# A change to a kernel

A Trainium2 kernel in Tile for eight cores. Each change is traced through the code before it is run; then its result is given, and at the end why.

## The inputs

From the reference program:

~~~python
D_MODEL = 1024
BATCH = 1
SEQ = 256
DEPTH = 1
CHUNK = 64
D_MIX = D_MODEL
D_CONV = D_MIX // 2
D_LRU = D_MIX - D_CONV
CONV_GROUPS = 8
LRU_HEADS = 8
LRU_HEAD_DIM = D_LRU // LRU_HEADS
SHORT_CONV_WIDTH = 3
LRU_CONV_WIDTH = 4
LRU_C = 8.0
IN_COLS = 3 * D_CONV + 2 * D_LRU
N_EXPERTS = 32
TOP_K = 4
D_EXPERT = D_MODEL
SWIGLU_LIMIT = 7.0
SWIGLU_ALPHA = 1.702
EXPERT_BLOCK = 256
LN_EPS = 1e-5
DEEPNORM_ALPHA = (2.0 * DEPTH) ** 0.25
DEEPNORM_BETA = (8.0 * DEPTH) ** -0.25
kernel_name = "hybrid_conv_rglru_moe_deepnorm"
_drawn_inputs = setup_float32
def setup_float32(seed: int = 0) -> dict:
    key = jax.random.key(0)
    ks = jax.random.split(key, 22)
    f32 = jnp.float32
    nrm = lambda k, shape, s: jax.random.normal(k, shape, f32) * s
    u = jax.random.uniform(ks[11], (DEPTH, D_LRU), f32, minval=0.9, maxval=0.999)
    s = u ** (1.0 / LRU_C)
    lru_lambda = jnp.log(s) - jnp.log1p(-s)
    return {
        "x": nrm(ks[0], (BATCH, SEQ, D_MODEL), 1.0),
        "w_in": nrm(ks[1], (DEPTH, D_MODEL, IN_COLS), D_MODEL ** -0.5),
        "conv_w": nrm(ks[2], (DEPTH, SHORT_CONV_WIDTH, D_CONV), SHORT_CONV_WIDTH ** -0.5),
        "lru_conv_w": nrm(ks[3], (DEPTH, LRU_CONV_WIDTH, D_LRU), LRU_CONV_WIDTH ** -0.5),
        "lru_conv_b": nrm(ks[4], (DEPTH, D_LRU), 0.01),
        "w_rgate": nrm(ks[5], (DEPTH, LRU_HEADS, LRU_HEAD_DIM, LRU_HEAD_DIM), LRU_HEAD_DIM ** -0.5),
        "b_rgate": nrm(ks[6], (DEPTH, D_LRU), 0.01),
        "w_igate": nrm(ks[7], (DEPTH, LRU_HEADS, LRU_HEAD_DIM, LRU_HEAD_DIM), LRU_HEAD_DIM ** -0.5),
        "b_igate": nrm(ks[8], (DEPTH, D_LRU), 0.01),
        "lru_lambda": lru_lambda,
        "w_out": nrm(ks[9], (DEPTH, D_MIX, D_MODEL), D_MIX ** -0.5 * DEEPNORM_BETA),
        "ln1_g": 1.0 + nrm(ks[10], (DEPTH, D_MODEL), 0.02),
        "ln1_b": nrm(ks[12], (DEPTH, D_MODEL), 0.02),
        "w_router": nrm(ks[13], (DEPTH, D_MODEL, N_EXPERTS), D_MODEL ** -0.5),
        "b_router": nrm(ks[14], (DEPTH, N_EXPERTS), 0.01),
        "w_gate_up": nrm(ks[15], (DEPTH, N_EXPERTS, D_MODEL, 2 * D_EXPERT), D_MODEL ** -0.5),
        "b_gate_up": nrm(ks[16], (DEPTH, N_EXPERTS, 2 * D_EXPERT), 0.01),
        "w_down": nrm(ks[17], (DEPTH, N_EXPERTS, D_EXPERT, D_MODEL), D_EXPERT ** -0.5 * DEEPNORM_BETA),
        "b_down": nrm(ks[18], (DEPTH, N_EXPERTS, D_MODEL), 0.01),
        "ln2_g": 1.0 + nrm(ks[19], (DEPTH, D_MODEL), 0.02),
        "ln2_b": nrm(ks[20], (DEPTH, D_MODEL), 0.02),
    }
def setup_float32(seed=0):
    import zlib
    import numpy as np
    out = dict(_drawn_inputs(seed))
    spreads = {}
    factors = {'lru_conv_b': 3.111,
     'b_rgate': 64.0,
     'b_igate': 44.491,
     'b_router': 3.451,
     'b_gate_up': 8.0,
     'b_down': 8.0,
     'ln2_g': 8.054,
     'ln2_b': 8.37}
    for name, (base, spread) in spreads.items():
        noise = np.random.default_rng([zlib.crc32(name.encode()), seed]).standard_normal(out[name].shape)
        drawn = base * np.exp(spread * noise) if base else spread * noise
        out[name] = jnp.asarray(drawn.astype(out[name].dtype))
    for name, factor in factors.items():
        out[name] = (out[name] * factor).astype(out[name].dtype)
    return out
def setup_inputs():
    return {k: jnp.asarray(v).astype(jnp.bfloat16) for k, v in setup_float32(0).items()}
~~~

## The kernel

This version passes the check below.

~~~python
import concourse.bass as bass
from concourse import mybir
from contextlib import ExitStack
BF = mybir.dt.bfloat16
F32 = mybir.dt.float32
I32 = mybir.dt.int32
U32 = mybir.dt.uint32
ALU = mybir.AluOpType
ACTF = mybir.ActivationFunctionType
AX = mybir.AxisListType
SHARD = ("core_a", "core_b", "hbm")
GROUPS = [list(range(8))]
ALPHA = 2.0 ** 0.25
ALPHA_HI = 1.1875
EPS = 1e-5
CAP = 64
def input_shard_spec():
    return {
        "w_in": (None, None, SHARD),
        "conv_w": (None, None, SHARD),
        "lru_conv_w": (None, None, SHARD),
        "lru_conv_b": (None, SHARD),
        "w_rgate": (None, SHARD, None, None),
        "b_rgate": (None, SHARD),
        "w_igate": (None, SHARD, None, None),
        "b_igate": (None, SHARD),
        "lru_lambda": (None, SHARD),
        "w_gate_up": (None, SHARD, None, None),
        "b_gate_up": (None, SHARD, None),
        "w_down": (None, SHARD, None, None),
        "b_down": (None, SHARD, None),
    }
def kernel(tc, ins, outs):
    nc = tc.nc
    pe, dve, act, pool = nc.tensor, nc.vector, nc.scalar, nc.gpsimd
    E = mybir.EngineType
    out = outs[0]
    ins = {k: v[:] for k, v in ins.items()}
    sync = mybir.DependencyInfo(mybir.DependencyClass.Sync, mybir.DependencyReason.DATA)
    with ExitStack() as st:
        sb = st.enter_context(tc.sbuf_pool(name="sb", bufs=1))
        wpool = st.enter_context(tc.sbuf_pool(name="wpool", bufs=27))
        mxs = ExitStack()
        mx = mxs.enter_context(tc.sbuf_pool(name="mx", bufs=1))
        def S(shape, dt=F32, name=None):
            return sb.tile(shape, dt, name=name)
        def X(shape, dt=F32, name=None):
            return mx.tile(shape, dt, name=name)
        pid_sp = nc.sync.partition_id()
        pid_act = nc.scalar.partition_id()
        pid_dve = nc.vector.partition_id()
        x_sb = X([128, 2, 1024], BF, "x_sb")
        nc.sync.dma_start(out=x_sb[:], in_=ins["x"][0].rearrange("(p t) d -> p t d", t=2))
        vrow = X([8, 128], BF, "vrow")
        dve.memset(vrow[:], 0.0)
        ones = S([128, 512], BF, "ones")
        dve.memset(ones[:], 1.0)
        v = S([128, 128], I32, "v")
        pool.iota(v[:], [[1, 128]], base=0, channel_multiplier=-1)
        ident = S([128, 128], BF, "ident")
        dve.tensor_scalar(ident[:], v[:], 0, None, ALU.is_equal)
        win = X([128, 8, 320], BF, "win")
        wsrc = ins["w_in"][0].rearrange("(k p) f -> p k f", p=128)
        vec = S([128, 8], BF, "vec")
        for i in range(2):
            (nc.scalar if i else nc.sync).dma_start(out=win[:, 4 * i:4 * i + 4, :], in_=wsrc[:, 4 * i:4 * i + 4, :])
        nc.scalar.dma_start(out=vrow[0:4, 64:128], in_=ins["lru_conv_w"][0])
        nc.scalar.dma_start(out=vrow[7:8, 64:128], in_=ins["lru_lambda"])
        nc.sync.dma_start(out=vrow[0:3, 0:64], in_=ins["conv_w"][0])
        pool.dma_start(out=vrow[4:5, 64:128], in_=ins["lru_conv_b"])
        pool.dma_start(out=vrow[5:6, 64:128], in_=ins["b_rgate"])
        pool.dma_start(out=vrow[6:7, 64:128], in_=ins["b_igate"])
        wrg = X([128, 64], BF, "wrg")
        wig = X([128, 64], BF, "wig")
        pool.dma_start(out=wrg[64:128, :], in_=ins["w_rgate"][0, 0])
        pool.dma_start(out=wig[64:128, :], in_=ins["w_igate"][0, 0])
        wo = X([128, 1024], BF, "wo")
        wosrc = ins["w_out"][0]
        for h in range(2):
            nc.sync.dma_start(out=wo[64 * h:64 * h + 64, :], in_=wosrc[bass.ds(pid_sp * 64 + 512 * h, 64), :])
        wrt = S([128, 8, 32], BF, "wrt")
        pool.dma_start(out=wrt[:].rearrange("p (j c) e -> p j (c e)", c=2), in_=ins["w_router"][0].rearrange("(j p c) e -> p j (c e)", p=128, c=2))
        brt = S([32, 32], BF, "brt")
        pool.dma_start(out=brt[:], in_=ins["b_router"].broadcast_to([32, 32]))
        gbr = S([4, 4, 256], BF, "gbr")
        for i, nm in enumerate(("ln1_g", "ln1_b", "ln2_g", "ln2_b")):
            pool.dma_start(out=gbr[:, i, :], in_=ins[nm][0].rearrange("(j c) -> j c", j=4))
        bgu = S([4, 2048], BF, "bgu")
        pool.dma_start(out=bgu[:], in_=ins["b_gate_up"][0])
        bdn = S([4, 1024], BF, "bdn")
        pool.dma_start(out=bdn[:], in_=ins["b_down"][0])
        iota64 = S([128, 64], BF, "iota64")
        pool.iota(iota64[:], [[1, 64]], base=0, channel_multiplier=0, allow_small_or_imprecise_dtypes=True)
        iota32 = iota64[0:32, 0:32]
        ve = S([4, 256], I32, "ve")
        pool.iota(ve[:], [[1, 4], [0, 64]], base=0, channel_multiplier=-1)
        vj = S([4, 128], I32, "vj")
        pool.iota(vj[:], [[0, 2], [1, 4], [0, 16]], base=0, channel_multiplier=-1)
        wq = []
        def wload(shape, src, after=None, depth=3):
            t = wpool.tile(shape, BF, name="wt", tag="wt")
            d = nc.sync.dma_start(out=t[:], in_=src)
            if len(wq) >= depth:
                tc.add_manual_dep(d.ins, wq[-depth].ins.name, sync, reason="stream depth")
            if after is not None:
                tc.add_manual_dep(d.ins, after.ins.name, sync, reason="send first")
            wq.append(d)
            return t
        gsrc = ins["w_gate_up"][0].rearrange("e (k p) f -> e k p f", p=128)
        dsrc = ins["w_down"][0].rearrange("e (k p) f -> e p k f", p=128)
        wg_t = {}
        wd_t = {}
        jobs = [("g", e, k) for e in range(4) for k in range(8)] + [("d", c, e) for c in range(4) for e in range(4)][:-2] + [("l", 2, 0, 4), ("l", 2, 4, 4), ("l", 3, 0, 4), ("l", 3, 4, 2), ("l", 3, 6, 2)]
        last = {}
        def stream(n, after=None, depth=3):
            for i in range(min(n, len(jobs))):
                kind, a, b, *n = jobs.pop(0)
                if kind == "g":
                    wg_t[a, b] = wload([128, 2048], gsrc[a, b], after if i == 0 else None, depth)
                elif kind == "l":
                    t = wload([128, n[0], 256], dsrc[a, :, b:b + n[0], 768:1024], None, depth)
                    for k in range(n[0]):
                        last[a, b + k] = t[:, k, :]
                else:
                    wd_t[a, b] = wload([128, 8, 256], dsrc[b, :, :, 256 * a:256 * a + 256], after if i == 0 else None, depth)
        stream(3)
        eps_t = S([128, 1], F32, "eps_t")
        dve.memset(eps_t[:], EPS)
        upper = S([128, 128], BF, "upper")
        va = S([128, 128], I32, "va")
        Mf = S([128, 128], F32, "Mf")
        selt = S([128, 2, 32], BF, "selt")
        eoh = S([4, 256], BF, "eoh")
        selj = S([4, 128], BF, "selj")
        sel2 = [selt[:, jj, :] for jj in range(2)]
        pool.tensor_scalar(eoh[:], ve[:], 0, None, ALU.is_equal)
        pool.tensor_scalar(selj[:], vj[:], 0, None, ALU.is_equal)
        def consts():
            dve.tensor_scalar(upper[:], v[:], 0, None, ALU.is_gt)
            dve.tensor_scalar(va[:], v[:], 15, None, ALU.bitwise_and)
            dve.memset(Mf[:], 0.0)
            dve.memset(selt[:], 0.0)
            for t in range(2):
                r = slice(64 * t, 64 * t + 64)
                dve.tensor_scalar(Mf[r, r], va[r, r], 0, 1.0 / 1024, ALU.is_equal, ALU.mult)
                dve.tensor_scalar(selt[:, t, 16 * t:16 * t + 16], va[:, 16 * t:16 * t + 16], 0, None, ALU.is_equal)
        res = S([128, 2, 1024], BF, "res")
        pool.memset(res[:], 0.0)
        warm = S([1, 2], F32, "warm")
        dve.memset(warm[:], 1.0)
        act.activation(warm[:, 0:1], warm[:, 1:2], ACTF.Exp)
        H = slice(64, 128)
        L = slice(0, 64)
        xT = X([128, 8, 256], BF, "xT")
        mixf = X([128, 256], F32, "mixf")
        mixh = X([128, 256], BF, "mixh")
        mixl = X([128, 256], BF, "mixl")
        selx = S([128, 2, 2, 32], BF, "selx")
        gb4 = S([128, 4, 256], BF, "gb4")
        vh = S([128, 2], F32, "vh")
        snd = X([64, 8, 256], BF, "snd")
        rcv = X([64, 8, 256], BF, "rcv")
        NS = 1
        zs = X([128, 2, NS, 1024], BF, "zs")
        zr = X([128, 2, NS, 1024], BF, "zr")
        x1A = S([128, 2, 1024], BF, "x1A")
        own = S([128, 2, 2, 4], BF, "own")
        cst = ExitStack()
        cc = cst.enter_context(tc.collective(replica_groups=GROUPS, shared_outs=[rcv[:], zr[:], x1A[:], own[:]], sems=4))
        with tc.psum_pool(name="psA", bufs=1) as ps, tc.manual_schedule(engines={E.PE, E.DVE, E.Activation}):
            wu = ps.tile([128, 512], F32, name="wu")
            def spin(n):
                for _ in range(n):
                    pe.matmul(wu[:], lhsT=ones[:, 0:128], rhs=ones[:], start=True, stop=True)
            dve.memset(snd[:], 0.0)
            dve.memset(selx[:], 0.0)
            consts()
            spin(8)
            tps = []
            for kk in range(2):
                tp = ps.tile([128, 4, 2, 128], BF, name="tp", tag="tp", bufs=2)
                for j in range(4):
                    for t in range(2):
                        k = 4 * kk + j
                        pe.transpose(tp[:, j, t, :], x_sb[:, t, 128 * k:128 * k + 128], ident[:])
                tps.append(tp)
            for kk in range(2):
                o = xT[:, 4 * kk:4 * kk + 4, :].rearrange("d k (p t) -> d k t p", t=2)
                (dve.tensor_copy if kk == 0 else act.copy)(o, tps[kk][:])
            pA = ps.tile([128, 256], F32, name="pA")
            pB = ps.tile([128, 256], F32, name="pB")
            pC = ps.tile([128, 256], F32, name="pC")
            pR = ps.tile([128, 2, 256], F32, name="pR")
            for i, c in enumerate((ALPHA_HI, ALPHA - ALPHA_HI)):
                for jj in range(2):
                    act.activation(selx[:, i, jj, 16 * jj:16 * jj + 16], ident[:, bass.ds(pid_act * 16, 16)], ACTF.Copy, scale=c)
            tv = ps.tile([128, 8], BF, name="tv")
            pe.transpose(tv[:], vrow[:], ident[0:8, 0:8])
            dve.tensor_copy(out=vec[:], in_=tv[:])
            lam = vec[H, 7:8]
            sp = S([128, 4], F32, "sp")
            dve.tensor_copy(out=sp[H, 3:4], in_=lam)
            dve.scalar_tensor_tensor(sp[H, 0:1], sp[H, 3:4], -1.0, lam, ALU.mult, ALU.max)
            act.activation(sp[H, 1:2], sp[H, 0:1], ACTF.Exp, scale=-1.0)
            act.activation(sp[H, 1:2], sp[H, 1:2], ACTF.Ln, bias=1.0)
            vf = S([128, 8], F32, "vf")
            dve.tensor_copy(out=vf[H, 0:5], in_=vec[H, 0:5])
            act.activation(warm[:, 0:1], sp[64:65, 1:2], ACTF.Tanh, scale=0.0)
            dve.tensor_scalar(vh[H, :], vec[H, 5:7], 0.5, None, ALU.mult)
            for n, p in enumerate((pA, pB, pC)):
                w = min(128, 320 - 128 * n)
                for k in range(8):
                    pe.matmul(p[0:w, :], lhsT=win[:, k, 128 * n:128 * n + w], rhs=xT[:, k, :], start=k == 0, stop=k == 7)
                for i in range(w // 64):
                    plast = dve.tensor_copy(out=snd[:, bass.ds((pid_dve * 5 + (2 * n + i)) % 8, 1), :],
                                            in_=p[64 * i:64 * i + 64, :].unsqueeze(1))
            inc = cc.remote_dma_broadcast_einops(rcv[:], snd[:], remote_sem=cc.sems[0], rearrange="R P S F -> S P R F")
            cc.wait_inc(cc.sems[0], inc, acquire=[rcv[:]])
            stream(9, plast)
            def sect(s, pid):
                return rcv[:, bass.ds(((pid + 8 * s) * 13) // 64, 1), :]
            cB = X([128, 256], BF, "cB")
            cC = X([128, 256], BF, "cC")
            rX = X([128, 256], BF, "rX")
            rG = X([128, 256], BF, "rG")
            ch = X([128, 256], F32, "ch")
            dve.tensor_copy(out=rX[H, :].unsqueeze(1), in_=sect(3, pid_dve))
            act.copy(rG[H, :].unsqueeze(1), sect(4, pid_act))
            dve.tensor_copy(out=cC[L, :].unsqueeze(1), in_=sect(1, pid_dve))
            dve.tensor_copy(out=cB[L, :].unsqueeze(1), in_=sect(0, pid_dve))
            u = X([128, 256], F32, "u")
            ub = X([128, 256], BF, "ub")
            thr = X([128, 2, 256], F32, "thr")
            av = X([128, 256], F32, "av")
            tl = X([128, 256], F32, "tl")
            a2 = X([128, 256], F32, "a2")
            iu = X([128, 256], F32, "iu")
            hh = X([128, 256], F32, "hh")
            x2 = X([128, 256], F32, "x2")
            yc = X([128, 256], F32, "yc")
            nsp4 = S([128, 1], F32, "nsp4")
            psp4 = S([128, 1], F32, "psp4")
            dve.tensor_scalar(u[H, :], rX[H, :], vf[H, 3:4], vf[H, 4:5], ALU.mult, ALU.add)
            for s in (1, 2, 3):
                dve.scalar_tensor_tensor(u[H, s:], rX[H, :256 - s], vf[H, 3 - s:4 - s], u[H, s:], ALU.mult, ALU.add)
            act.activation(x2[H, :], rG[H, :], ACTF.Square)
            act.copy(ub[H, :], u[H, :])
            act.copy(ch[L, :].unsqueeze(1), sect(2, pid_act))
            pe.matmul(pR[H, 0, :], lhsT=wrg[H, :], rhs=ub[H, :], start=True, stop=True)
            pe.matmul(pR[H, 1, :], lhsT=wig[H, :], rhs=ub[H, :], start=True, stop=True)
            spin(24)
            dve.tensor_scalar(sp[H, 2:3], sp[H, 3:4], -1.0, 0.0, ALU.mult, ALU.max)
            dve.tensor_tensor(sp[H, 2:3], sp[H, 2:3], sp[H, 1:2], ALU.add)
            dve.tensor_scalar(nsp4[H], sp[H, 2:3], -4.0, None, ALU.mult)
            dve.tensor_scalar(psp4[H], sp[H, 2:3], 4.0, None, ALU.mult)
            pool.tensor_scalar(x2[H, :], x2[H, :], 0.044715, 1.0, ALU.mult, ALU.add)
            pool.tensor_tensor(x2[H, :], x2[H, :], rG[H, :], ALU.mult)
            act.activation(x2[H, :], x2[H, :], ACTF.Tanh, scale=0.7978845608028654)
            act.activation(thr[H, 0, :], pR[H, 0, :], ACTF.Tanh, bias=vh[H, 0:1], scale=0.5)
            act.activation(av[H, :], thr[H, 0, :], ACTF.Exp, bias=nsp4[H], scale=nsp4[H])
            act.activation(tl[H, :], thr[H, 0, :], ACTF.Tanh, bias=psp4[H], scale=psp4[H])
            act.activation(thr[H, 1, :], pR[H, 1, :], ACTF.Tanh, bias=vh[H, 1:2], scale=0.5)
            dve.tensor_copy(out=vf[L, 0:3], in_=vec[L, 0:3])
            dve.tensor_tensor(ch[L, :], ch[L, :], cC[L, :], ALU.mult)
            dve.tensor_scalar(yc[L, :], ch[L, :], vf[L, 2:3], None, ALU.mult)
            dve.tensor_tensor(a2[H, :], av[H, :], av[H, :], ALU.mult)
            dve.scalar_tensor_tensor(tl[H, :], a2[H, :], 1.0, tl[H, :], ALU.add, ALU.mult)
            act.activation(tl[H, :], tl[H, :], ACTF.Sqrt)
            dve.scalar_tensor_tensor(iu[H, :], thr[H, 1, :], 1.0, u[H, :], ALU.add, ALU.mult)
            for s in (1, 2):
                dve.scalar_tensor_tensor(yc[L, s:], ch[L, :256 - s], vf[L, 2 - s:3 - s], yc[L, s:], ALU.mult, ALU.add)
            dve.tensor_tensor(mixf[L, :], yc[L, :], cB[L, :], ALU.mult)
            dve.scalar_tensor_tensor(iu[H, :], iu[H, :], 0.5, tl[H, :], ALU.mult, ALU.mult)
            dve.tensor_tensor_scan(hh[H, :], av[H, :], iu[H, :], 0.0, ALU.mult, ALU.add)
            dve.scalar_tensor_tensor(x2[H, :], x2[H, :], 1.0, rG[H, :], ALU.add, ALU.mult)
            dve.scalar_tensor_tensor(mixf[H, :], x2[H, :], 0.5, hh[H, :], ALU.mult, ALU.mult)
            act.copy(mixh[:], mixf[:])
            dve.tensor_tensor(mixl[:], mixf[:], mixh[:], ALU.subtract)
        with tc.psum_pool(name="psB", bufs=1) as ps, tc.manual_schedule(engines={E.PE, E.DVE, E.Activation}):
            zp = [ps.tile([128, 512], F32, name=f"zp{i}") for i in range(4)]
            for t in range(2):
                for h in range(2):
                    for i, m in enumerate((mixh, mixl)):
                        pe.matmul(zp[2 * t + h][:], lhsT=m[:].rearrange("p (a t) -> p t a", t=2)[:, t, :], rhs=wo[:, 512 * h:512 * h + 512],
                                  start=i == 0, stop=i == 1)
            for t in range(2):
                for h in range(2):
                    zlast = (act.copy if h else dve.tensor_copy)(zs[:, t, 0, 512 * h:512 * h + 512], zp[2 * t + h][:])
            if NS == 2:
                for t in range(2):
                    for h in range(2):
                        dve.tensor_tensor(zs[:, t, 1, 512 * h:512 * h + 512], zp[2 * t + h][:], zs[:, t, 0, 512 * h:512 * h + 512], ALU.subtract)
            for h in range(2):
                gp = ps.tile([128, 2, 256], F32, name="gp", tag="gp", bufs=2)
                pe.matmul(gp[:].rearrange("p i c -> p (i c)"), lhsT=selj[:], rhs=gbr[:, 2 * h:2 * h + 2, :].rearrange("p i c -> p (i c)"), start=True, stop=True)
                act.copy(gb4[:, 2 * h:2 * h + 2, :], gp[:])
        inc = cc.remote_dma_broadcast_einops(zr[:].rearrange("p t n f -> p (t n f)"), zs[:].rearrange("p t n f -> p (t n f)"),
                                             remote_sem=cc.sems[1], rearrange="R (S q) f -> S (R q) f")
        cc.wait_inc(cc.sems[1], inc, acquire=[zr[:]])
        stream(3, zlast)
        def own_start(zz, rh, rl):
            for z in zz:
                pe.matmul(z[:], lhsT=ident[:], rhs=rh, start=True, stop=False)
                pe.matmul(z[:], lhsT=ident[:], rhs=rl, start=False, stop=False)
        def own_add(zz, j, src, sel, start=False, stop=True):
            jp, jj = divmod(j, 2)
            for z in zz:
                for t in range(2):
                    g = 32 * (2 * t + jp)
                    pe.matmul(z[g:g + 32, :], lhsT=sel[jj], rhs=src[:, t, :], start=start, stop=stop and jj == 1, tile_position=(0, g))
        def layer_norm(pst, zz, gi, bi, dst, tag):
            z = S([128, 256], F32, "z" + tag)
            zq = S([128, 256], F32, "zq" + tag)
            s = S([128, 2], F32, "s" + tag)
            mv = S([128, 4], F32, "mv" + tag)
            dve.tensor_scalar(z[:], zz[0][:], 1.0, 0.0, ALU.mult, ALU.add, accum_out=s[:, 0:1])
            act.activation(zq[:], zz[1][:], ACTF.Square, accum_out=s[:, 1:2])
            for p in pst:
                pe.matmul(p[:], lhsT=Mf[:], rhs=s[:], start=True, stop=True)
            dve.scalar_tensor_tensor(mv[:, 2:3], pst[0][:, 0:1], pst[0][:, 0:1], eps_t[:], ALU.mult, ALU.subtract, reverse1=True)
            act.activation(mv[:, 3:4], pst[1][:, 1:2], ACTF.Sqrt, bias=mv[:, 2:3])
            dve.scalar_tensor_tensor(z[:], z[:], pst[0][:, 0:1], gb4[:, gi, :], ALU.subtract, ALU.mult)
            dve.reciprocal(mv[:, 3:4], mv[:, 3:4])
            dve.scalar_tensor_tensor(dst, z[:], mv[:, 3:4], gb4[:, bi, :], ALU.mult, ALU.add)
        x1f = S([128, 256], F32, "x1f")
        x1h = S([128, 256], BF, "x1h")
        x1l = S([128, 256], BF, "x1l")
        x1T = S([128, 4, 4, 2, 16], BF, "x1T")
        route = S([32, 8, 2, 4], BF, "route")
        xg = S([128, 8, 4 * CAP], BF, "xg")
        GT = S([128, 2, 2, 128], BF, "GT")
        gT = S([4, 2, 128], BF, "gT")
        posm = S([128, 2, 4], F32, "posm")
        gh = S([128, 2, 4], F32, "gh")
        P = S([128, 2, 4, CAP], BF, "P")
        G = S([128, 2, 4, CAP], BF, "G")
        def build_pg(P, G):
            for t in range(2):
                dve.tensor_tensor(P[:, t], iota64.unsqueeze(1).broadcast_to([128, 4, CAP]),
                                  posm[:, t, :].unsqueeze(2).broadcast_to([128, 4, CAP]), ALU.is_equal)
            for t in range(2):
                dve.tensor_tensor(G[:, t], P[:, t], gh[:, t, :].unsqueeze(2).broadcast_to([128, 4, CAP]), ALU.mult)
        def gather(ps, P, xg, tag="pg"):
            for k in range(8):
                pg = ps.tile([128, 4 * CAP], F32, name="pg", tag=tag, bufs=2)
                for t in range(2):
                    pe.matmul(pg[:], lhsT=x1A[:, t, 128 * k:128 * k + 128], rhs=P[:, t].rearrange("p j s -> p (j s)"), start=t == 0, stop=t == 1)
                (dve.tensor_copy if k % 2 else act.copy)(xg[:, k, :], pg[:])
        def transpose_g(ps, G, GT, tag="ptr"):
            ptr = ps.tile([128, 2, 2, 128], BF, name="ptr", tag=tag, bufs=2 if tag == "Y" else None)
            for pr in range(2):
                for t in range(2):
                    pe.transpose(ptr[:, pr, t, :], G[:, t, 2 * pr:2 * pr + 2, :].rearrange("p j s -> p (j s)"), ident[:])
            act.copy(GT[:], ptr[:])
        with tc.psum_pool(name="psC", bufs=1) as ps:
            zz = [ps.tile([128, 256], F32, name=f"zz{i}") for i in range(2)]
            for j in range(4):
                for i in range(2):
                    own_add(zz, j, x_sb[:, :, 256 * j:256 * j + 256], [selx[:, i, jj, :] for jj in range(2)], j % 2 == 0 and i == 0, False)
            for j in range(4):
                own_add(zz, j, zr[:, :, 0, 256 * j:256 * j + 256], sel2)
            layer_norm([ps.tile([128, 2], F32, name=f"pst{i}", tag="sm", bufs=2) for i in range(2)], zz, 0, 1, x1f[:], "1")
            xlast = act.copy(x1h[:], x1f[:])
            act.activation(warm[:, 0:1], x1h[0:1, 0:1], ACTF.Exp)
            dve.tensor_tensor(x1l[:], x1f[:], x1h[:], ALU.subtract)
            i1 = cc.remote_dma_broadcast_einops(
                x1A[:].rearrange_multi_partition("(R q) t (j c) -> R q t j c", R=8, j=4),
                x1h[:].rearrange_multi_partition("(t j q) c -> t j q c", t=2, j=4),
                remote_sem=cc.sems[2], repeat="R t j q c -> S R q t j c")
            stream(2, xlast)
            ptx = ps.tile([128, 2, 2, 128], BF, name="ptx")
            for i, m in enumerate((x1h, x1l)):
                for c2 in range(2):
                    pe.transpose(ptx[:, c2, i, :], m[:].rearrange("r (p c) -> r c p", c=2)[:, c2, :], ident[:])
            dve.tensor_copy(out=x1T[:].rearrange("p n j t q -> p n t j q"), in_=ptx[:].rearrange("p c i (t j q) -> p (c i) t j q", t=2, j=4))
            pl = ps.tile([32, 32], F32, name="pl", tag="sm", bufs=2)
            for k in range(8):
                for i in range(2):
                    pe.matmul(pl[:], lhsT=x1T[:, 2 * (k % 2) + i, k // 2].rearrange("p t q -> p (t q)"), rhs=wrt[:, k, :],
                              start=k == 0 and i == 0, stop=k == 7 and i == 1)
            lg = S([32, 32], F32, "lg")
            m8 = S([32, 8], F32, "m8")
            ix = S([32, 8], U32, "ix")
            ixf = S([32, 8], F32, "ixf")
            nm = S([32, 1], F32, "nm")
            ex = S([32, 32], F32, "ex")
            eq = S([32, 32, 4], BF, "eq")
            sl = S([32, 32], F32, "sl")
            den = S([32, 1], F32, "den")
            dve.tensor_tensor(lg[:], pl[:], brt[:], ALU.add)
            dve.max(m8[:], lg[:])
            dve.tensor_scalar(nm[:], m8[:, 0:1], -1.0, None, ALU.mult)
            act.activation(ex[:], lg[:], ACTF.Exp, bias=nm[:])
            dve.max_index(ix[:], m8[:], lg[:])
            dve.tensor_copy(out=ixf[:], in_=ix[:])
            dve.tensor_tensor(eq[:], iota32.unsqueeze(2).broadcast_to([32, 32, 4]), ixf[:, 0:4].unsqueeze(1).broadcast_to([32, 32, 4]), ALU.is_equal)
            dve.tensor_reduce(sl[:], eq[:], AX.X, ALU.add)
            dve.scalar_tensor_tensor(ex[:], ex[:], 1.0, sl[:], ALU.mult, ALU.mult, accum_out=den[:])
            dve.tensor_copy(out=route[:, :, 0, :], in_=sl[:].rearrange("p (s j) -> p s j", j=4))
            dve.reciprocal(den[:], den[:])
            rlast = dve.tensor_scalar(route[:, :, 1, :], ex[:].rearrange("p (s j) -> p s j", j=4), den[:], None, ALU.mult)
            i2 = cc.remote_dma_broadcast_einops(
                own[:].rearrange_multi_partition("(R q) t a j -> R q t (a j)", R=8),
                route[:].rearrange_multi_partition("(t q) S a j -> t q S (a j)", t=2),
                remote_sem=cc.sems[3], rearrange="R t q S f -> S R q t f")
            cc.wait_inc(cc.sems[2], i1, acquire=[x1A[:]])
            cc.wait_inc(cc.sems[3], i2, acquire=[own[:]])
            cst.close()
            stream(len(jobs), rlast, 8)
            pp = ps.tile([128, 2, 4], F32, name="pp", tag="sm", bufs=2)
            pe.matmul(pp[:, 0, :], lhsT=upper, rhs=own[:, 0, 0, :], start=True, stop=True)
            pe.matmul(pp[:, 1, :], lhsT=upper, rhs=own[:, 1, 0, :], start=True, stop=False)
            pe.matmul(pp[:, 1, :], lhsT=ones[:, 0:128], rhs=own[:, 0, 0, :], start=False, stop=True)
            dve.tensor_scalar(posm[:], own[:, :, 0, :], -1000.0, 1000.0, ALU.mult, ALU.add)
            dve.tensor_scalar(gh[:], own[:, :, 1, :], 0.5, None, ALU.mult)
            dve.tensor_tensor(posm[:], posm[:], pp[:], ALU.add)
            build_pg(P, G)
            gather(ps, P, xg)
            transpose_g(ps, G, GT)
            Gd = S([128, 2, 4, 2, CAP], BF, "Gd")
            for t in range(2):
                pool.tensor_copy(out=Gd[:, t], in_=G[:, t].unsqueeze(2).broadcast_to([128, 4, 2, CAP]))
            GTd = S([128, 4, 2, 128], BF, "GTd")
            for e in range(0, 4, 2):
                ptd = ps.tile([128, 2, 2, 128], BF, name="ptd", tag="ptr")
                for i in range(2):
                    for t in range(2):
                        pe.transpose(ptd[:, i, t, :], Gd[:, t, e + i].rearrange("p a s -> p (a s)"), ident[:])
                act.copy(GTd[:, e:e + 2], ptd[:])
            ptr2 = ps.tile([128, 2, 128], BF, name="ptr2", tag="ptr")
            for t in range(2):
                pe.transpose(ptr2[0:4, t, :], own[:, t, 1, :], ident[:])
            act.copy(gT[:], ptr2[0:4])
            pcn = ps.tile([128, 4], F32, name="pcn", tag="sm", bufs=2)
            for t in range(2):
                pe.matmul(pcn[:], lhsT=ones[:, 0:128], rhs=own[:, t, 0, :], start=t == 0, stop=t == 1)
            cmx = S([128, 1], F32, "cmx")
            dve.tensor_reduce(cmx[:], pcn[:], AX.X, ALU.max)
            cmi = S([128, 1], I32, "cmi")
            dve.tensor_scalar(cmx[:], cmx[:], 1.0, -1.0, ALU.max, ALU.add)
            dve.tensor_copy(out=cmi[:], in_=cmx[:])
            dve.tensor_scalar(cmi[:], cmi[:], 6, 2, ALU.arith_shift_right, ALU.logical_shift_left)
        ryh = S([128, 256], BF, "ryh")
        ryl = S([128, 256], BF, "ryl")
        act.activation(ryh[:], x1f[:], ACTF.Copy, scale=ALPHA)
        dve.scalar_tensor_tensor(ryl[:], x1f[:], ALPHA, ryh[:], ALU.mult, ALU.subtract)
        mxs.close()
        def up_mm(ps, e, xg, wt, tags=("hg", "hl")):
            hg = ps.tile([128, 8, CAP], F32, name="hg", tag=tags[0], bufs=2)
            hl = ps.tile([128, 8, CAP], F32, name="hl", tag=tags[1], bufs=2)
            for m in range(16):
                h = (hg, hl)[m // 8]
                pe.matmul(h[:, m % 8, :], lhsT=bgu[:, 128 * m:128 * m + 128], rhs=eoh[:, 64 * e:64 * e + 64], start=m % 8 == 0, stop=False)
            for k in range(8):
                w = wt(k)
                for m in range(16):
                    h = (hg, hl)[m // 8]
                    pe.matmul(h[:, m % 8, :], lhsT=w[:, 128 * m:128 * m + 128], rhs=xg[:, k, CAP * e:CAP * e + CAP],
                              start=False, stop=k == 7 and m % 8 == 7)
            return hg, hl
        def up_act(tmp, e, hg, hl, actT):
            gg = tmp.tile([128, 8, CAP], F32, name="gg", tag="gg")
            th = tmp.tile([128, 8, CAP], F32, name="th", tag="th")
            ll = tmp.tile([128, 8, CAP], F32, name="ll", tag="ll")
            dve.tensor_scalar(gg[:], hg[:], 7.0, None, ALU.min)
            act.activation(th[:], gg[:], ACTF.Tanh, scale=0.851)
            dve.tensor_scalar(ll[:], hl[:], 7.0, -7.0, ALU.min, ALU.max)
            dve.scalar_tensor_tensor(gg[:], th[:], 1.0, gg[:], ALU.add, ALU.mult)
            dve.scalar_tensor_tensor(actT[:, e], ll[:], 1.0, gg[:], ALU.add, ALU.mult)
        def down_pair(ps, tmp, pr, actT, wt):
            Y = ps.tile([128, 256], F32, name="Y", tag="Y", bufs=2)
            es = (2 * pr, 2 * pr + 1)
            w = {e: wt(e) for e in es}
            for e, k in [(e, k) for k in range(8) for e in es]:
                o = 64 * (e % 2)
                pe.matmul(Y[o:o + 64, :], lhsT=actT[:, e, k, :], rhs=w[e][:, k, :], start=k == 0, stop=k == 7)
            yt = tmp.tile([128, 256], BF, name="yt", tag=f"yt{pr}", bufs=2)
            (dve.tensor_copy if pr else act.copy)(yt[:], Y[:])
            return yt
        ex = st.enter_context(tc.sbuf_pool(name="ex", bufs=1))
        actT = S([128, 4, 8, CAP], BF, "actT")
        ysA = ex.tile([128, 3, 2, 256], BF, name="ysA")
        ysB = ex.tile([128, 2, 256], BF, name="ysB")
        rcA = ex.tile([128, 3, 2, 256], BF, name="rcA")
        rcB = ex.tile([128, 2, 256], BF, name="rcB")
        actS = ex.tile([64, 2, 128], BF, name="actS")
        AK = ex.tile([128, 2, 2, 128], BF, name="AK")
        fin = ex.tile([128, 256], BF, name="fin")
        finA = [ex.tile([128, 512], BF, name=f"finA{g}") for g in range(4)]
        with tc.psum_pool(name="psD", bufs=1) as ps, tc.sbuf_pool(name="tmp", bufs=1) as tmp, tc.manual_schedule(engines={E.PE, E.DVE, E.Activation}):
            for e in range(4):
                h = up_mm(ps, e, xg, lambda k: wg_t[e, k])
                if e < 3:
                    up_act(tmp, e, *h, actT)
            def overflow(e):
                def O(shape, dt, name, bufs=1):
                    return tmp.tile(shape, dt, name=name, tag=name, bufs=bufs)
                def Q(shape, dt, name, tag):
                    return ps.tile(shape, dt, name=name, tag=tag, bufs=2)
                cur = O([128, 2, 1], F32, "cur")
                dve.tensor_scalar(cur[:], posm[:, :, bass.ds(e, 1)], -float(CAP), None, ALU.add)
                dve.tensor_copy(out=posm[:, :, bass.ds(e, 1)], in_=cur[:])
                ghe = O([128, 2, 1], F32, "ghe")
                dve.tensor_copy(out=ghe[:], in_=gh[:, :, bass.ds(e, 1)])
                eoe = O([4, CAP], BF, "eoe")
                dve.tensor_copy(out=eoe[:], in_=eoh[:, bass.ds(e * 64, CAP)])
                Pe = O([128, 2, CAP], BF, "Pe")
                Ge = O([128, 2, CAP], BF, "Ge")
                for t in range(2):
                    dve.tensor_tensor(Pe[:, t], iota64[:], cur[:, t, :].broadcast_to([128, CAP]), ALU.is_equal)
                    dve.tensor_tensor(Ge[:, t], Pe[:, t], ghe[:, t, :].broadcast_to([128, CAP]), ALU.mult)
                xe = O([128, 8, CAP], BF, "xe")
                pg = Q([128, 8, CAP], F32, "pgo", "cb")
                for k in range(8):
                    for t in range(2):
                        pe.matmul(pg[:, k], lhsT=x1A[:, t, 128 * k:128 * k + 128], rhs=Pe[:, t], start=t == 0, stop=t == 1)
                act.copy(xe[:], pg[:])
                GTe = O([CAP, 2, 128], BF, "GTe")
                pt = Q([CAP, 2, 128], BF, "pto", "Y")
                for t in range(2):
                    pe.transpose(pt[:, t], Ge[:, t], ident[:])
                act.copy(GTe[:], pt[:])
                ho = [Q([CAP, 512], F32, f"ho{n}", ("cb", "Y")[n // 2]) for n in range(4)]
                for n in range(4):
                    pe.matmul(ho[n][:], lhsT=eoe[:], rhs=bgu[:, 512 * n:512 * n + 512], start=True, stop=False)
                for k in range(8):
                    w = O([128, 2048], BF, "ow", 2)
                    pool.dma_start(out=w[:], in_=gsrc[bass.ds(e, 1), k].rearrange("o p f -> (o p) f"))
                    for n in range(4):
                        pe.matmul(ho[n][:], lhsT=xe[:, k], rhs=w[:, 512 * n:512 * n + 512], start=False, stop=k == 7)
                ao = O([CAP, 1024], BF, "ao")
                for n in range(2):
                    gg = O([CAP, 512], F32, "ogg")
                    th = O([CAP, 512], F32, "oth")
                    ll = O([CAP, 512], F32, "oll")
                    dve.tensor_scalar(gg[:], ho[n][:], 7.0, None, ALU.min)
                    act.activation(th[:], gg[:], ACTF.Tanh, scale=0.851)
                    dve.tensor_scalar(ll[:], ho[2 + n][:], 7.0, -7.0, ALU.min, ALU.max)
                    dve.scalar_tensor_tensor(gg[:], th[:], 1.0, gg[:], ALU.add, ALU.mult)
                    dve.scalar_tensor_tensor(ao[:, 512 * n:512 * n + 512], ll[:], 1.0, gg[:], ALU.add, ALU.mult)
                aT = O([128, 8, CAP], BF, "aT")
                pa = Q([128, 8, CAP], BF, "pao", "cb")
                for k in range(8):
                    pe.transpose(pa[:, k], ao[:, 128 * k:128 * k + 128], ident[0:CAP, 0:CAP])
                act.copy(aT[:], pa[:])
                Yo = [Q([CAP, 512], F32, f"Yo{n}", "Y") for n in range(2)]
                for k in range(0, 8, 2):
                    w = O([128, 2, 1024], BF, "ow", 2)
                    pool.dma_start(out=w[:], in_=dsrc[bass.ds(e, 1), :, k:k + 2, :].rearrange("o p k f -> (o p) k f"))
                    for kk in range(2):
                        for n in range(2):
                            pe.matmul(Yo[n][:], lhsT=aT[:, k + kk], rhs=w[:, kk, 512 * n:512 * n + 512], start=k + kk == 0, stop=k + kk == 7)
                yo = O([CAP, 1024], BF, "yo")
                for n in range(2):
                    act.copy(yo[:, 512 * n:512 * n + 512], Yo[n][:])
                for t in range(2):
                    for n in range(2):
                        co = Q([128, 512], F32, "co", "cb")
                        pe.matmul(co[:], lhsT=GTe[:, t], rhs=yo[:, 512 * n:512 * n + 512], start=True, stop=True)
                        r = res[:, t, 512 * n:512 * n + 512]
                        dve.tensor_tensor(r, co[:], r, ALU.add)
            wu = ps.tile([128, 512], F32, name="wu", tag="hg", bufs=2)
            for _ in range(6):
                pe.matmul(wu[:], lhsT=ones[:, 0:128], rhs=ones[:], start=True, stop=True)
            turns = nc.values_load(cmi[0:1, 0:1], min_val=0, max_val=12)
            with tc.If(turns > 0):
                with tc.For_i(0, turns) as i:
                    overflow(i % 4)
            up_act(tmp, 3, *h, actT)
            act.activation(warm[:, 0:1], actT[0:1, 3, 0, 0:1], ACTF.Sqrt, scale=0.0)
            with tc.collective(replica_groups=GROUPS, shared_outs=[rcA[:], rcB[:]] + [f[:] for f in finA], sems=6) as cc:
                pat = "R (S q) f -> S (R q) f"
                cbs = {}
                ysb = {}
                yts = []
                Ys = {}
                Wd = lambda c: lambda e: wd_t[c, e][:]
                def bias(c):
                    cbs[c] = []
                    for t in range(2):
                        cb = ps.tile([128, 256], F32, name="cb", tag="hg" if c % 2 else "cb", bufs=2)
                        pe.matmul(cb[:], lhsT=gT[:, t, :], rhs=bdn[:, 256 * c:256 * c + 256], start=True, stop=False)
                        pe.matmul(cb[:], lhsT=ident[:], rhs=res[:, t, 256 * c:256 * c + 256], start=False, stop=False)
                        cbs[c].append(cb)
                def pair(c, pr):
                    ysb[c, pr] = down_pair(ps, tmp, pr, actT, Wd(c))
                def combine(c):
                    for t in range(2):
                        for pr in range(2):
                            pe.matmul(cbs[c][t][:], lhsT=GT[:, pr, t, :], rhs=ysb[c, pr][:], start=False, stop=pr == 1)
                        (act.copy if t else dve.tensor_copy)(ysA[:, c, t, :], cbs[c][t][:])
                def gate_t():
                    pt = ps.tile([64, 2, 128], BF, name="pt", tag="hl", bufs=2)
                    for k in range(2):
                        pe.transpose(pt[:, k, :], actT[:, 3, 6 + k, :], ident[:])
                    act.copy(actS[:], pt[:])
                def gate_m():
                    pk = ps.tile([128, 2, 2, 128], F32, name="pk", tag="hl", bufs=2)
                    for k in range(2):
                        pe.matmul(pk[:, k], lhsT=actS[:, k, :], rhs=GTd[0:64, 3], start=k == 0, stop=k == 1)
                    act.copy(AK[:], pk[:])
                def solo(e, ks):
                    if ks[0] == 0:
                        Ys[e] = ps.tile([128, 256], F32, name="Y", tag="Y", bufs=2)
                    n = 6 if e == 3 else 8
                    for k in ks:
                        o = 64 * (k in (2, 3, 5) if e == 3 else (k // 2) % 2)
                        pe.matmul(Ys[e][o:o + 64, :], lhsT=actT[:, e, k, :], rhs=last[e, k] if e > 1 else wd_t[3, e][:, k, :],
                                  start=k in (0, 2), stop=k in ((4, 5) if e == 3 else (5, 7)))
                    if ks[-1] >= n - 1:
                        yt = tmp.tile([128, 256], BF, name="yt", tag=f"yt{e % 2}", bufs=2)
                        (dve.tensor_copy if e % 2 else act.copy)(yt[:], Ys[e][:])
                        yts.append(yt)
                def combine1(e):
                    for t in range(2):
                        pe.matmul(cbs[3][t][:], lhsT=GTd[:, e, t, :], rhs=yts[e][:], start=False, stop=e == 3)
                def direct(k):
                    for t in range(2):
                        pe.matmul(cbs[3][t][:], lhsT=AK[:, k - 6, t, :], rhs=last[3, k], start=False, stop=False)
                KS = (0, 2, 1, 3, 4, 6, 5, 7)
                bias(0)
                pair(0, 0)
                gate_t()
                pair(0, 1)
                bias(1)
                gate_m()
                combine(0)
                pair(1, 0)
                pair(1, 1)
                bias(2)
                combine(1)
                pair(2, 0)
                bias(3)
                pair(2, 1)
                zz = [ps.tile([128, 256], F32, name=f"zw{i}", tag="hl", bufs=2) for i in range(2)]
                own_start(zz, ryh[:], ryl[:])
                solo(0, KS)
                combine(2)
                iA = cc.remote_dma_broadcast_einops(rcA[:].rearrange("p c t f -> p (c t f)"), ysA[:].rearrange("p c t f -> p (c t f)"),
                                                    remote_sem=cc.sems[0], rearrange=pat)
                solo(1, KS)
                combine1(0)
                solo(2, KS[:4])
                combine1(1)
                solo(2, KS[4:])
                solo(3, KS[:4])
                solo(3, (4, 5))
                combine1(2)
                direct(6)
                direct(7)
                combine1(3)
                for t in range(2):
                    (act.copy if t else dve.tensor_copy)(ysB[:, t, :], cbs[3][t][:])
                iB = cc.remote_dma_broadcast_einops(rcB[:].rearrange("p t f -> p (t f)"), ysB[:].rearrange("p t f -> p (t f)"),
                                                    remote_sem=cc.sems[1], rearrange=pat)
                cc.wait_inc(cc.sems[0], iA, acquire=[rcA[:]])
                for j in range(3):
                    own_add(zz, j, rcA[:, j], sel2)
                cc.wait_inc(cc.sems[1], iB, acquire=[rcB[:]])
                own_add(zz, 3, rcB[:], sel2)
                layer_norm([ps.tile([128, 2], F32, name=f"pst{i}", tag="cb", bufs=2) for i in range(2)], zz, 2, 3, fin[:], "2")
                for g in range(4):
                    inc = cc.remote_dma_broadcast_einops(
                        finA[g][:].rearrange_multi_partition("(R q) (j c) -> R q j c", R=8, j=2),
                        fin[32 * g:32 * g + 32, :].rearrange_multi_partition("(j q) c -> j q c", j=2),
                        remote_sem=cc.sems[2 + g], repeat="R j q c -> S R q j c")
                    cc.wait_inc(cc.sems[2 + g], inc, acquire=[finA[g][:]])
        for g in range(4):
            t, jp = divmod(g, 2)
            (nc.scalar if g % 2 else nc.sync).dma_start(
                out=out[0].rearrange("(p t) d -> t p d", t=2)[t][:, 512 * jp:512 * jp + 512], in_=finA[g][:])
~~~

## The check

Each version is built for the chip and then run in the instruction-level simulator with its race detector on. The run must end, and the outputs must be finite and agree with the reference within bounds. A version can fail by a data race, a semaphore race, a deadlock, NaN or inf, wrong values, a read of memory that it has not written, or a refusal by the build. The simulator fills memory that was never written with NaN and refuses most reads of bytes that still belong to an earlier tile. Tile gives a tile its slot at its first write; tiles of one tag take their slots in the order in which the code first writes them, while other ready work may be reordered; a deadlock over slots is found when the kernel is built.

## Change 1, to the kernel above

~~~diff
--- before.py
+++ after.py
@@ -79,7 +79,10 @@
         for h in range(2):
             nc.sync.dma_start(out=wo[64 * h:64 * h + 64, :], in_=wosrc[bass.ds(pid_sp * 64 + 512 * h, 64), :])
         wrt = S([128, 8, 32], BF, "wrt")
-        pool.dma_start(out=wrt[:].rearrange("p (j c) e -> p j (c e)", c=2), in_=ins["w_router"][0].rearrange("(j p c) e -> p j (c e)", p=128, c=2))
+        wraw = X([128, 256], BF, "wraw")
+        pool.dma_start(out=wraw[:], in_=ins["w_router"][0].rearrange("(p k) e -> p (k e)", k=8))
+        vw = X([128, 4, 128], I32, "vw")
+        selw = X([128, 4, 128], BF, "selw")
         brt = S([32, 32], BF, "brt")
         pool.dma_start(out=brt[:], in_=ins["b_router"].broadcast_to([32, 32]))
         gbr = S([4, 4, 256], BF, "gbr")
@@ -124,6 +127,7 @@
                 else:
                     wd_t[a, b] = wload([128, 8, 256], dsrc[b, :, :, 256 * a:256 * a + 256], after if i == 0 else None, depth)
         stream(3)
+        pool.iota(vw[:], [[-1, 4], [1, 128]], base=0, channel_multiplier=-4)
         eps_t = S([128, 1], F32, "eps_t")
         dve.memset(eps_t[:], EPS)
         upper = S([128, 128], BF, "upper")
@@ -175,7 +179,7 @@
             dve.memset(snd[:], 0.0)
             dve.memset(selx[:], 0.0)
             consts()
-            spin(8)
+            spin(6)
             tps = []
             for kk in range(2):
                 tp = ps.tile([128, 4, 2, 128], BF, name="tp", tag="tp", bufs=2)
@@ -214,6 +218,8 @@
                 for i in range(w // 64):
                     plast = dve.tensor_copy(out=snd[:, bass.ds((pid_dve * 5 + (2 * n + i)) % 8, 1), :],
                                             in_=p[64 * i:64 * i + 64, :].unsqueeze(1))
+            dve.tensor_scalar(vw[:], vw[:], 127, None, ALU.bitwise_and)
+            dve.tensor_scalar(selw[:], vw[:], 0, None, ALU.is_equal)
             inc = cc.remote_dma_broadcast_einops(rcv[:], snd[:], remote_sem=cc.sems[0], rearrange="R P S F -> S P R F")
             cc.wait_inc(cc.sems[0], inc, acquire=[rcv[:]])
             stream(9, plast)
@@ -294,6 +300,13 @@
                 gp = ps.tile([128, 2, 256], F32, name="gp", tag="gp", bufs=2)
                 pe.matmul(gp[:].rearrange("p i c -> p (i c)"), lhsT=selj[:], rhs=gbr[:, 2 * h:2 * h + 2, :].rearrange("p i c -> p (i c)"), start=True, stop=True)
                 act.copy(gb4[:, 2 * h:2 * h + 2, :], gp[:])
+            pw = ps.tile([128, 4, 64], F32, name="pw")
+            for j in range(4):
+                g = slice(32 * j, 32 * j + 32)
+                for m in range(4):
+                    pe.matmul(pw[:, j, :], lhsT=selw[g, m, :], rhs=wraw[g, 64 * m:64 * m + 64],
+                              start=j == 0 and m == 0, stop=j == 3 and m == 3, tile_position=(32 * j, 0))
+            act.copy(wrt[:].rearrange("p k e -> p (k e)"), pw[:].rearrange("p j f -> p (j f)"))
         inc = cc.remote_dma_broadcast_einops(zr[:].rearrange("p t n f -> p (t n f)"), zs[:].rearrange("p t n f -> p (t n f)"),
                                              remote_sem=cc.sems[1], rearrange="R (S q) f -> S (R q) f")
         cc.wait_inc(cc.sems[1], inc, acquire=[zr[:]])
~~~

### Trace

1. Hunks in order.
 - `wrt` loses its DMA. `wraw` [128,256] BF is loaded from `w_router` as `(p k) e -> p (k e)`. `vw` [128,4,128] I32 and `selw` [128,4,128] BF join pool `mx`.
 - `pool.iota(vw...)` is added after `stream(3)`.
 - `spin(8)` becomes `spin(6)`.
 - Two DVE ops mask `vw` and make `selw` after the `snd` copies.
 - In `psB`, a new tile `pw` [128,4,64] F32 takes 16 matmuls with `tile_position=(32*j, 0)`, and `act.copy` fills `wrt`.

2. Is the new weight layout the old one? The old `wrt[p, 2j+c, e]` is row d = 256j + 2p + c. Now `wraw[p, 32k+e]` is row 8p+k. For p = 32j+r and k = 2m+c, d = 256j + 8r + 2m + c, so the target partition is 4r+m.
 The iota gives i - m - 4p, and masking by 127 leaves zero exactly at i = (4p+m) mod 128 = 4r+m.
 First: p=0, m=0 gives i=0. Middle: p=33, m=2 gives i=6. Last: p=127, m=3 gives i=127, since 127-3-508 = -384 = -3·128.
 The slice `64*m:64*m+64` is (c,e), and `pw`'s (j,c,e) order flattens to `wrt`'s (k,e) with k = 2j+c. The mapping is right, and each output receives one product by 1.0 plus zeros, so bf16 weights survive.

3. Who writes the new bytes before their read? `wraw` is written whole by its Pool DMA, `vw` by the iota over all 128 partitions, `selw` by `ALU.is_equal`, and `pw` over all four 64-column blocks. `wrt` is written by `act.copy(wrt[:]...)` before the logits matmul reads `wrt[:, k, :]` in `psC`. Tile tracks these dependencies. DVE works `vw` in SBUF as I32, in place over identical elements. No unwritten read appears.

4. Does SBUF still hold? Per partition, small tiles rounded to 32 B:
 `wpool` is 27 × 4096 = 110592.
 `mx` before: 4096+256+5120+128+128+2048 = 11776; `xT`, `mixf`, `mixh`, `mixl` add 6144; `snd`, `rcv`, `zs`, `zr` add 16384; `cB`, `cC`, `rX`, `rG` add 2048; `ch`, `u`, `ub`, `thr` add 4608; seven 1024-byte tiles add 7168. That is 48128. The new three add 512+2048+1024, giving 51712.
 `sb`: through `selj` 14464; through `own` 25056; through both layer norms' tiles 29408; through `G` 40352; router scratch 800, then `Gd`, `GTd`, `cmx`/`cmi`, `ryh`/`ryl` and `actT` bring it to 50432.
 Total 212736 against about 208 KiB. It fits by about 100 bytes, with a little uncertainty over padding. Later `ex` (14336) and `tmp` replace `mx`. About 30 KB for `tmp` keeps that phase below the first.

5. PSUM space: `zp0..3` take four banks, `gp` two, and `pw` is 4·64·4 = 1024 bytes, one bank. Seven of eight are used.

6. Are the accumulation bits right? Only j=0, m=0 has `start`. With M=128 it clears the bank in all four quadrants. j=0, m=1 adds on columns 0-63. j=1, m=0 has no `start` and finds bits clear on columns 64-127, so it overwrites, and m=1..3 add. j=3, m=3 stops. Taken serially, the sums are right.

7. Are those 16 matmuls serial on the array? `selw[g, m, :]` and `wraw[g, ...]` have K=32 at partitions 32j..32j+31, so j selects one of four disjoint row tiles: 0, 32, 64, 96. M=128 spans all column groups, so every j writes the same four quadrants, and every j writes the one bank of `pw`.
 The neighbouring pair j=0, m=3 and j=1, m=0 is issued back to back in PE's program order. The latter's LDWEIGHTS targets a row group that the former does not occupy, so the load may be pulled ahead and the two matmuls overlap. The Trainium skill's TensorE page describes exactly this overlap for distinct row groups, with starts about 4 ns apart.
 Its PSUM page states that different row tiles cannot access one bank at the same time, that software must order them, and that such writes into one bank × quadrant raise the collision error at four or more fp32 columns. Here N = 64.

8. Does a line order the row tiles? Between trips of `for j in range(4)` stands no other engine's work, no `add_manual_dep`, and no read of `pw`; the only consumer is the `act.copy` after the loop. Tile gives two TensorE instructions queue order alone, which falls short precisely across row tiles. Disjoint columns 64j..64j+63 do not help, since the conflict goes by bank and quadrant. One tile `pw` serves all four row tiles. The suspicion stands at three boundaries: j 0→1, 1→2, 2→3.

9. Could existing code show the same pattern as harmless? `own_add` uses `tile_position=(0, g)`: column tiles, disjoint quadrants, K=128. The K=4 bias matmuls followed by K=128 share rows 0-31, so their row groups overlap. The `wrg`/`wig` matmuls share rows 64-127. None writes one bank from disjoint row tiles; the new loop is the first.

10. Remaining places. `spin(6)` only removes two warm-up matmuls into `wu`, which nothing reads. The two DVE ops precede the broadcast and touch neither `snd` nor `rcv`. The added ACT copy waits for `pw` and holds no semaphore of `cc`. No cycle arises: `pw` waits on `selw`, which DVE finishes in `psA`. Pool's iota waits on nothing unusual.

11. Weighing: the arithmetic, the bits and the memory check out, SBUF by a thin margin. The fault met first is in `psB`: unordered PE writes from different row tiles into `pw`'s bank. The forecast is a PSUM bank conflict, reported as a race. The residual doubt is whether the detector models row-tile overlap between two TensorE instructions; a build refusal for space is a distant second.

Verdict before the run: it fails with a data race (chance of passing: 27 in 100).

### Result

The version failed with a data race.

~~~text
concourse.bass_interp.WorkerRaceCondition: Worker process crashed during simulation: 1 (exit code 1), 2 (exit code 1), 3 (exit code 1), 4 (exit code 1), 5 (exit code 1), 6 (exit code 1), 7 (exit code 1), 8 (exit code 1)
Worker 1 raised bass_rust.PsumBankConflict: PSUM bank conflict (core 0): PE WRITE(pw_419) and the earlier PE WRITE(pw_419) both use PSUM bank 6, partitions 0-31, and nothing orders them: the earlier instruction is PE instruction #174 and engine PE is only synchronized with PE instructions through #146. PSUM collision: two Tensor Engine matmuls from different row tiles (stationary operands at SBUF partitions 0 and 32, tiling mode 32x128) write the same PSUM bank quadrant (partitions 0-127 and 0-127) without ordering. The PE array runs different row tiles of one tiling mode concurrently; on trn2 [cut]
Prior Instruction I-423 :  PE Matmult out=[dt.float32@pw_419_set:[[256, 128], [1, 64]]] in=[dt.bfloat16@wraw_137_set+192:[[256, 32], [1, 64]], dt.bfloat16@selw_140_set+384:[[512, 32], [1, 128]]] start_tensor_calc=False stop_tensor_calc=False tile_size=(32, 128) tile_position=(0, 0) ldweights=False  layer=timed_kernel
Current Instruction I-424 :  PE Matmult out=[dt.float32@pw_419_set+64:[[256, 128], [1, 64]]] in=[dt.bfloat16@wraw_137_set+8192:[[256, 32], [1, 64]], dt.bfloat16@selw_140_set+16384:[[512, 32], [1, 128]]] start_tensor_calc=False stop_tensor_calc=False tile_size=(32, 128) tile_position=(32, 0) ldweights=False  layer=timed_kernel
Prior Instruction Traceback:
File "kernel.py", line 307, in kernel
pe.matmul(pw[:, j, :], lhsT=selw[g, m, :], rhs=wraw[g, 64 * m:64 * m + 64],
Current Instruction Traceback:
File "kernel.py", line 307, i
~~~

## Trying a fix

Steps 7 and 8 found it. I-423 is j=0, m=3 and I-424 is j=1, m=0: row tiles 0 and 32, both writing `pw_419` in bank 6. The repair must give each row tile its own bank; the drained `zp` slots supply four.

~~~diff
--- before.py
+++ after.py
@@ -284,5 +284,5 @@
             dve.tensor_tensor(mixl[:], mixf[:], mixh[:], ALU.subtract)
         with tc.psum_pool(name="psB", bufs=1) as ps, tc.manual_schedule(engines={E.PE, E.DVE, E.Activation}):
-            zp = [ps.tile([128, 512], F32, name=f"zp{i}") for i in range(4)]
+            zp = [ps.tile([128, 512], F32, name=f"zp{i}", tag=f"zp{i}", bufs=1) for i in range(4)]
             for t in range(2):
                 for h in range(2):
@@ -301,11 +301,11 @@
                 pe.matmul(gp[:].rearrange("p i c -> p (i c)"), lhsT=selj[:], rhs=gbr[:, 2 * h:2 * h + 2, :].rearrange("p i c -> p (i c)"), start=True, stop=True)
                 act.copy(gb4[:, 2 * h:2 * h + 2, :], gp[:])
-            pw = ps.tile([128, 4, 64], F32, name="pw")
             for j in range(4):
                 g = slice(32 * j, 32 * j + 32)
+                pw = ps.tile([128, 64], F32, name=f"pw{j}", tag=f"zp{j}", bufs=1)
                 for m in range(4):
-                    pe.matmul(pw[:, j, :], lhsT=selw[g, m, :], rhs=wraw[g, 64 * m:64 * m + 64],
-                              start=j == 0 and m == 0, stop=j == 3 and m == 3, tile_position=(32 * j, 0))
-            act.copy(wrt[:].rearrange("p k e -> p (k e)"), pw[:].rearrange("p j f -> p (j f)"))
+                    pe.matmul(pw[:], lhsT=selw[g, m, :], rhs=wraw[g, 64 * m:64 * m + 64],
+                              start=m == 0, stop=m == 3, tile_position=(32 * j, 0))
+                act.copy(wrt[:, 2 * j:2 * j + 2, :].rearrange("p k e -> p (k e)"), pw[:])
         inc = cc.remote_dma_broadcast_einops(zr[:].rearrange("p t n f -> p (t n f)"), zs[:].rearrange("p t n f -> p (t n f)"),
                                              remote_sem=cc.sems[1], rearrange="R (S q) f -> S (R q) f")
~~~

Each row tile now writes only its own bank, with its own `start` and `stop`. PSUM needs six banks instead of seven and SBUF is unchanged. Each `pw` waits for the `zs` copy that drains its `zp`; those copies stand earlier in the code and wait on nothing later, so no cycle forms. The remaining risk is a fault that the first race hid, such as wrong router weights, but the mapping in step 2 holds. Chance of passing: 90 in 100.

The patched version passed the check.

The run confirms that the race is gone and that the outputs agree with the reference; the patched version was not run on a chip. The patch cures the fault: each row tile writes a bank of its own, and the reordered weights stay. It gives up the freedom of each slice's matmuls to run before the `zs` copy that drains their slot. The two spare banks with the two `gp` slots could have served too. The try's "must" is too strict: the rule also allows one shared bank if the writes of different row tiles into it are ordered. The `zp` tag line was not tested alone.

## Why change 1 failed

The rule that decides the case is in the message and in the Trainium skill's PSUM page: different row tiles may not access one PSUM bank at the same time, and software must order them. Before the change the DMA filled `wrt` directly, so no matmul was split by rows. On a chip that page measured error 1004 at four or more fp32 columns per matmul; here there are 64.

The trace in hindsight. Steps 7 and 8 decided it. Step 4's 212736 bytes agrees with a recount of the tiles at 32-byte padding; the runs show only that the space sufficed. The first result settles step 11's doubt: the detector does model row-tile overlap between two TensorE instructions. The failing run gave no output to test steps 2 and 6. The patched version keeps step 2's mapping and agrees with the reference; it sets `start` at m=0 in every bank, so step 6's single `start` over one shared bank was not tested.

To carry over. When matmuls run on different row tiles, whether as slices of one product or as separate products, check whether any two that nothing orders write one PSUM bank and quadrant; disjoint columns and program order on TensorE do not make that safe.
